# A change to a kernel

A Trainium2 kernel in Tile. Each change is traced through the code before it is run; then its result is given, and at the end why.

## The inputs

From the reference program:

~~~python
D_MODEL = 2048
BATCH = 1
SEQ = 256
DEPTH = 1
EPS = 1e-6
ROPE_THETA = 500000.0
HEAD_DIM = 128
ROPE_DIM = HEAD_DIM // 4
GDN_HEADS = 8
GDN_DK = HEAD_DIM
GDN_DV = HEAD_DIM
GDN_CONV = 4
GDN_CHUNK = 64
NSA_HEADS = 16
NSA_GROUPS = 2
NSA_HPG = NSA_HEADS // NSA_GROUPS
NSA_DK = HEAD_DIM
CMP_LEN = 32
CMP_STRIDE = 16
CMP_HIDDEN = 256
SLC_LEN = 64
SLC_TOPK = 16
WIN = 512
NSA_QBLOCK = 64
PEER_HEADS = 8
PEER_NKEYS = 128
PEER_EXPERTS = PEER_NKEYS * PEER_NKEYS
PEER_QDIM = 256
PEER_TOPK = 16
PEER_TOKBLOCK = 128
GDN_QK_W = GDN_HEADS * GDN_DK
GDN_V_W = GDN_HEADS * GDN_DV
NSA_Q_W = NSA_HEADS * NSA_DK
NSA_KV_W = NSA_GROUPS * NSA_DK
IN_WIDTHS = (GDN_QK_W, GDN_QK_W, GDN_V_W, GDN_V_W, GDN_HEADS, GDN_HEADS,
             NSA_Q_W, NSA_KV_W, NSA_KV_W, NSA_KV_W, NSA_KV_W, NSA_KV_W, NSA_KV_W, 3 * NSA_HEADS,
             D_MODEL, D_MODEL)
D_IN = 2 * GDN_QK_W + 2 * GDN_V_W + 2 * GDN_HEADS + NSA_Q_W + 6 * NSA_KV_W + 3 * NSA_HEADS + 2 * D_MODEL
NEG = -1e30
~~~

The reference program's inputs, by name, type and shape:

~~~text
x: float32 [1, 256, 2048]
c: float32 [1, 2048]
positions: int32 [1, 256]
ada_w: float32 [1, 2048, 12288]
ada_b: float32 [1, 12288]
norm1_w: float32 [1, 2048]
norm2_w: float32 [1, 2048]
w_in: float32 [1, 2048, 11840]
gdn_conv_w: float32 [1, 4, 3072]
gdn_A_log: float32 [1, 8]
gdn_dt_bias: float32 [1, 8]
gdn_norm_w: float32 [1, 128]
cmp_pos_k: float32 [1, 32, 128]
cmp_w1_k: float32 [1, 4096, 256]
cmp_w2_k: float32 [1, 256, 128]
cmp_pos_v: float32 [1, 32, 128]
cmp_w1_v: float32 [1, 4096, 256]
cmp_w2_v: float32 [1, 256, 128]
w_branch_gdn: float32 [1, 1024, 2048]
w_branch_nsa: float32 [1, 2048, 2048]
w_out: float32 [1, 2048, 2048]
peer_wq: float32 [1, 2048, 2048]
peer_keys1: float32 [1, 8, 128, 128]
peer_keys2: float32 [1, 8, 128, 128]
peer_u: float32 [1, 16384, 2048]
peer_v: float32 [1, 16384, 2048]
final_norm_w: float32 [2048]
~~~

## The kernel

This version passes the check below. Parts that the changes do not touch are left out, as marked.

~~~python
from contextlib import ExitStack
import numpy as np
import concourse.bass as bass
from concourse import mybir
F32 = mybir.dt.float32
F32R = mybir.dt.float32r
BF = mybir.dt.bfloat16
I32 = mybir.dt.int32
U32 = mybir.dt.uint32
AF = mybir.ActivationFunctionType
OP = mybir.AluOpType
AX = mybir.AxisListType
PSUM = bass.MemoryType.PSUM
DRAM = bass.MemoryType.DRAM
T = 256
D = 2048
KT = 16
EPS = 1e-6
NEG = -1e30
NHG = 8
NHN = 16
SCALE = 128 ** -0.5
_OFF = {}
# ... lines 24 to 29 left out
def _cols(n, a, w):
    return list(range(_OFF[n] + a, _OFF[n] + a + w))
# ... lines 32 to 44 left out
CHUNKS = _chunks()
WIN_AT = {}
_at = 0
for _n, _c in CHUNKS:
    WIN_AT[_n] = (_at, len(_c))
    _at += D * len(_c)
_CONSTS = {}
# ... lines 52 to 54 left out
    same = ch[:, None] == ch[None, :]
    parts = []
    def add(name, a):
        a = np.asarray(a, np.float32).reshape(128, -1)
        _CONSTS[name] = (sum(p.shape[1] for p in parts), a.shape[1])
        parts.append(a)
# ... lines 61 to 76 left out
    for tb in range(2):
# ... lines 78 to 87 left out
CONSTS = _const_array()
def _ktiled(w, width):
    K, N = w.shape
    return w.reshape(K // 256, 2, 128, N // width, width).transpose(3, 0, 2, 1, 4).reshape(-1)
# ... lines 92 to 114 left out
    d["wg"] = _ktiled(i["w_branch_gdn"][0], 512)
# ... lines 116 to 123 left out
def flat(ap, off, *dims):
    return bass.AP(tensor=ap.tensor, offset=ap.offset + off, ap=[list(x) for x in dims])
DBG = 0
FLY = 4
NMIX = 1
SLACK = 0.2
NAUX = 2
class Stop(Exception):
    pass
class Background:
    def __init__(self, cap, fill, pace):
        self.cap, self.queue, self.active = cap, [], []
        self.fill, self.pace, self.left = fill, pace, pace
        self.now = 0.0
    def add(self, gen):
        self.queue.append(gen)
    def chains(self, dt):
        self.now += dt
        while len(self.active) < self.cap and self.queue:
            self.active.append([self.queue.pop(0), 0.0])
        for task in list(self.active):
            task[1] -= dt
            if task[1] > 0:
                continue
            try:
                task[1] = (next(task[0]) or 0.0) + SLACK
            except StopIteration:
                self.active.remove(task)
    def step(self, dt):
        self.chains(dt)
        self.left -= dt
        if self.left <= 0:
            self.left += self.pace
            self.fill()
    def until(self, test):
        n = 0
        while not test():
            assert self.queue or self.active
            self.chains(0.5)
            n += 1
            if n % 3 == 0:
                self.fill()
        if n and DBG: import sys; print("UNTIL", n * 0.5, sys._getframe(1).f_code.co_name, sys._getframe(2).f_lineno, sys._getframe(1).f_lineno, [t[0].__name__ for t in self.active])
    def drain(self):
        self.until(lambda: not (self.queue or self.active))
class Tokens:
    def __init__(self, n):
        self.n = n
    def take(self, k=1):
        while self.n < k:
            yield
        self.n -= k
    def give(self, k=1):
        self.n += k
def build(nc, tc, A, out, dump=None, stop=None):
    dump = dump or (lambda n, a: None)
    def at(name):
        if stop == name:
            raise Stop()
# ... lines 183 to 191 left out
def _build(nc, tc, A, out, stacks, dump, at, stop_at):
    V, S, G, PE, SP = nc.vector, nc.scalar, nc.gpsimd, nc.tensor, nc.sync
    def stack():
        stacks.append(ExitStack())
        return stacks[-1]
    def pool(st, name, bufs=1, space=None, side=None):
        kw = {}
        if space is not None:
            kw["space"] = space
        if side is not None:
            kw["side"] = side
        return st.enter_context(tc.tile_pool(name=name, bufs=bufs, reuse_waits="tile", **kw))
    LEFT, RIGHT = "left", "right"
    top = stack()
    cst = pool(top, "cst", side=LEFT)
    pss = pool(top, "pss", 8, PSUM)
    dram = pool(top, "dram", 1, DRAM)
    def ps():
        return pss.tile([128, 512], F32, name="ps")
    def act(out, in_, func, bias=0.0, scale=1.0, **kw):
        return S.activation(out, in_, func, bias=bias, scale=scale, **kw)
    def acc2():
        bg.until(lambda: banks.n > 1)
        banks.n -= 2
        return [ps(), ps()]
    bg = Background(8, lambda: next(ada_gen, None), 5.0)
    done = set()
    banks = Tokens(6)
    def wait_for(what):
        while what not in done:
            yield
    def need(*what):
        bg.until(lambda: all(w in done for w in what))
    class Stream:
        def __init__(self, jobs, nraw, nsplit):
            self.st = stack()
            self.raws = pool(self.st, "raws", nraw, side=LEFT)
            self.his = pool(self.st, "his", nsplit, side=LEFT)
            self.los = pool(self.st, "los", nsplit, side=LEFT)
            self.jobs, self.nraw, self.nsplit = jobs, nraw, nsplit
            self.pieces = [(i, hf) for i, j in enumerate(jobs) for hf in range(2 if j[3] else 1)]
            self.raw, self.ready = [], []
            self.got = 0
            self.open_raw = 0
            self.open_cut = 0
            self.held = False
        def load(self):
            while len(self.raw) < len(self.jobs) and self.open_raw < self.nraw:
                src, off, n, _ = self.jobs[len(self.raw)]
                r = self.raws.tile([128, 1024], F32, name="raw")
                SP.dma_start(r[:, :n], flat(src, off, (n, 128), (1, n)))
                self.raw.append(r)
                self.open_raw += 1
        def advance(self, busy):
            self.load()
            while len(self.ready) < len(self.pieces):
                i, hf = self.pieces[len(self.ready)]
                if i >= len(self.raw):
                    break
                n, sp = self.jobs[i][2] // 2, self.jobs[i][3]
                if not sp:
                    self.ready.append((self.raw[i], None))
                    continue
                if self.open_cut + busy >= self.nsplit:
                    break
                r = self.raw[i][:, hf * n:(hf + 1) * n]
                h = self.his.tile([128, 512], F32R, name="whi")
                l = self.los.tile([128, 512], F32R, name="wlo")
                S.copy(h[:, :n], r)
                V.tensor_tensor(l[:, :n], r, h[:, :n], OP.subtract)
                self.ready.append((h, l))
                self.open_cut += 1
                if hf:
                    self.open_raw -= 1
                    self.load()
        def get(self):
            if self.held:
                self.open_raw -= 1
            self.advance(0)
            t = self.ready[self.got]
            self.held = t[1] is None
            if not self.held:
                self.open_cut -= 1
            self.got += 1
            self.advance(0 if self.held else 1)
            return t
        def close(self):
            assert self.got == len(self.pieces)
            self.st.close()
    csp = {}
    c_all, c_com = CONSTS.shape[1], _CONSTS["ones"][0]
    cT = cst.tile([128, KT], F32, name="cT")
    SP.dma_start(cT, A["cT"])
    ccom = cst.tile([128, c_com], F32, name="ccom")
    def C(name):
        o, w = _CONSTS[name]
        return ccom[:, o:o + w] if o < c_com else cfr[:, o - c_com:o - c_com + w]
    ident = C("ident")
    epst = cst.tile([128, 1], F32, name="epst")
    V.memset(epst, EPS)
    mcol = cst.tile([128, 4, KT], F32, name="mcol")
    modr = dram.tile([2, D], F32, name="modr")
    x1d = dram.tile([2, 128, D], F32, name="x1d")
    def jobs_w(src, off, w, kps):
        return [(src, off + kp * 256 * w, 2 * w, True) for kp in kps]
    def jobs_win(n, kps=range(8)):
        off, w = WIN_AT[n]
        return jobs_w(A["w_in"], off, w, kps)
    def jobs_ada(part, kg):
        return [(A["ada_w"], (part * 4 + kg) * D * 512 + kp * 256 * 512, 1024, False) for kp in range(8)]
    SH1, SC1, G1, SH2, SC2, G2 = range(6)
    ADA_LATE = [(part, kg) for part in (G1, SH2, SC2, G2) for kg in range(4)]
    cmp_left = [(A["cw1"], i * 128 * 1024, 1024, False) for i in range(16)]
    FIRST = ("c0", "h0", "h1")
    jobs = []
    for kg in range(5):
        if kg < 4:
            jobs += jobs_ada(SH1, kg) + jobs_ada(SC1, kg)
        if kg:
            for n in FIRST:
                jobs += jobs_win(n, (2 * kg - 2, 2 * kg - 1))
    side = set()
    def jobs_mixed(n, js, fill):
        for kp, j in enumerate(js):
            jobs.append(j)
            if fill and cmp_left:
                side.add((n, kp))
                jobs.append(cmp_left.pop(0))
    HEADS = [f"h{h}" for h in range(2, NHG)] + ["vcvs", "kskw", "vw"]
    COVER_G = ["ma0", "mb0", "ma1"]
    COVER_N = [["mb1"], ["ma2"], ["mb2"], ["ma3", "mb3"]]
    for n in HEADS + COVER_G:
        jobs_mixed(n, jobs_win(n), False)
    for j in range(4):
        for n in [f"nq{j}"] + COVER_N[j]:
            jobs_mixed(n, jobs_win(n), True)
    for j in range(4):
        jobs += jobs_w(A["wg"], j * 1024 * 512, 512, range(4))
        jobs += jobs_w(A["wn"], j * 2048 * 512, 512, range(8))
    for j in range(4):
        jobs += jobs_w(A["wo"], j * 2048 * 512, 512, range(8))
    assert not cmp_left
    stream = Stream(jobs, 4, 6)
    st_a = stack()
    sbp = pool(st_a, "adasb", side=LEFT)
    adabT = sbp.tile([128, 96], F32, name="adabT")
    n2T = sbp.tile([128, KT], F32, name="n2T")
    csb = sbp.tile([128, KT, 32], F32, name="csb")
    st_f = stack()
    cfp = pool(st_f, "cfr", side=LEFT)
    cfr = cfp.tile([128, c_all - c_com], F32, name="cfr")
    n1T = cfp.tile([128, KT], F32, name="n1T")
    cs = cfp.tile([128, KT], F32, name="cs")
# ... lines 345 to 348 left out
    V.tensor_copy(csb, cs[:, :, None].to_broadcast([128, KT, 32]))
    def lhs(tiles):
        return lambda k, tb: tiles[k // 4][:, k % 4, tb * 128:(tb + 1) * 128]
    def dense(accs, lhi, llo, w, kps, last, name=None):
        for kp in kps:
            for k in (2 * kp, 2 * kp + 1):
                h, l = stream.get()
                hs, ls = h[:, :w], l[:, :w]
                for tb in range(2):
                    a = accs[tb][:, :w]
                    PE.matmul(a, lhi(k, tb), hs, start=k == 0, stop=False)
                    PE.matmul(a, lhi(k, tb), ls, start=False, stop=False)
                    PE.matmul(a, llo(k, tb), hs, start=False, stop=k == last)
                    bg.step(3 * w / 2400)
            if (name, kp) in side:
                next(cmp_gen)
    def dense_all(n, lhi, llo, nk, w=512):
        a = acc2()
        dense(a, lhi, llo, w, range(nk // 2), nk - 1, n)
        return a
    def ada_tile(p, kp, r):
        for kk in range(2):
            g = 2 * (kp % 2) + kk
            PE.matmul(p[32 * g:32 * g + 32, :], csb[:, 2 * kp + kk, :], r[:, kk * 512:(kk + 1) * 512],
                      start=kp < 2, stop=kp > 5, tile_position=(0, 32 * g))
    def ada_sum(p):
        sb = sbp.tile([128, 512], F32, name="adas", bufs=1)
        S.copy(sb, p)
        return sb
    def ada_cols(sb, part, kg, at, nT=None):
        pc = ps()
        for db in range(4):
            PE.matmul(pc[:, db:db + 1], sb[:, db * 128:(db + 1) * 128], C("sel"), start=True, stop=True)
        ks = slice(4 * kg, 4 * kg + 4)
        V.tensor_tensor(mcol[:, at, ks], pc[:, 0:4], adabT[:, part * 16 + 4 * kg:part * 16 + 4 * kg + 4], OP.add)
        if nT is not None:
            V.scalar_tensor_tensor(mcol[:, at, ks], mcol[:, at, ks], 1.0, nT[:, ks], op0=OP.add, op1=OP.mult)
    def ada_row(sb, part, kg, at):
        pr = ps()
        PE.matmul(pr[0:1, :], C("selr"), sb, start=True, stop=True)
        S.copy(sb[0:1, :], pr[0:1, :])
        G.dma_start(modr[at:at + 1, kg * 512:(kg + 1) * 512], sb[0:1, :])
    def ada_end(sb, part, kg):
        if part in (G1, G2):
            G.dma_start(sb[1:2, :], flat(A["ada_b"], (part * 4 + kg) * 512, (512, 1), (1, 512)))
            yield 4.0
            ada_row(sb, part, kg, 0 if part == G1 else 1)
        else:
            yield 1.2
            ada_cols(sb, part, kg, 2 if part == SH2 else 3, None if part == SH2 else n2T)
        done.add((part, kg))
    def ada_late():
        js = sum((jobs_ada(*g) for g in ADA_LATE), [])
        raws, got = [], 0
        def load():
            while len(raws) < min(len(js), got + NAUX):
                src, off, n, _ = js[len(raws)]
                r = sbp.tile([128, 1024], F32, name="adar", bufs=NAUX)
                SP.dma_start(r, flat(src, off, (n, 128), (1, n)))
                raws.append(r)
        load()
        yield
        for part, kg in ADA_LATE:
            while banks.n < 1:
                yield
            banks.n -= 1
            p = ps()
            for kp in range(8):
                ada_tile(p, kp, raws[got])
                got += 1
                load()
                if kp < 7:
                    yield
            sb = ada_sum(p)
            banks.give()
            bg.add(ada_end(sb, part, kg))
            yield
    ada_gen = ada_late()
    def ada_until(*parts):
        def test():
            return all((part, kg) in done for part in parts for kg in range(4))
        while not test():
            next(ada_gen, None)
            bg.chains(0.5)
    st_h = stack()
    hp = pool(st_h, "hp", 8, side=RIGHT)
    st_x = stack()
    px = pool(st_x, "px", side=RIGHT)
    xnT = px.tile([128, KT, T], F32, name="xnT")
    x_ts = []
    for tb in range(2):
        x_t = px.tile([128, D], F32, name="x_t", bufs=2)
# ... lines 441 to 445 left out
    def x_task(tb):
        x_t = x_ts[tb]
        sq = px.tile([128, D], F32, name="sq")
        ss = px.tile([128, 2], F32, name="ss", bufs=2)
        act(sq, x_t, AF.Square, accum_out=ss[:, 0:1])
        act(ss[:, 1:2], ss[:, 0:1], AF.Sqrt, bias=epst, scale=1.0 / D)
        V.reciprocal(ss[:, 1:2], ss[:, 1:2])
        V.tensor_scalar(x_t, x_t, ss[:, 1:2], None, op0=OP.mult)
        for k4 in range(4):
            p = ps()
            for k in range(4):
                PE.transpose(p[:, k * 128:(k + 1) * 128], x_t[:, (4 * k4 + k) * 128:(4 * k4 + k + 1) * 128], ident)
            V.tensor_copy(xnT[:, 4 * k4:4 * k4 + 4, tb * 128:(tb + 1) * 128],
                          p.rearrange("p (k t) -> p k t", k=4))
    hhi, hlo = [], []
    c0, h0, h1 = acc2(), acc2(), acc2()
    def h_slice(kg):
        hi = hp.tile([128, 4, T], F32R, name="ht")
        lo = hp.tile([128, 4, T], F32R, name="ht")
        hhi.append(hi)
        hlo.append(lo)
        for k in range(4):
            kk = 4 * kg + k
            h32 = px.tile([128, T], F32, name="h32", bufs=2)
            act(hi[:, k, :], xnT[:, kk, :], AF.Identity, bias=mcol[:, 0, kk:kk + 1], scale=mcol[:, 1, kk:kk + 1])
            V.tensor_scalar(h32, xnT[:, kk, :], mcol[:, 1, kk:kk + 1], mcol[:, 0, kk:kk + 1], op0=OP.mult, op1=OP.add)
            V.tensor_tensor(lo[:, k, :], h32, hi[:, k, :], OP.subtract)
    for kg in range(5):
        if kg < 4:
            for part in (SH1, SC1):
                p = ps()
                for kp in range(8):
                    ada_tile(p, kp, stream.get()[0])
                if kg == 0 and part == SC1:
                    x_task(0)
                    x_task(1)
                sb = ada_sum(p)
                if part == SH1:
                    ada_cols(sb, SH1, kg, 0)
                else:
                    ada_cols(sb, SC1, kg, 1, n1T)
            h_slice(kg)
        if kg:
            for accs, n in ((c0, "c0"), (h0, "h0"), (h1, "h1")):
                dense(accs, lhs(hhi), lhs(hlo), WIN_AT[n][1], (2 * kg - 2, 2 * kg - 1), 15)
    st_x.close()
    def proj(n):
        return dense_all(n, lhs(hhi), lhs(hlo), KT, WIN_AT[n][1])
    st_o = stack()
    oaT = pool(st_o, "oaT", side=RIGHT)
    oah = oaT.tile([128, NHG, T], F32R, name="oah")
    oal = oaT.tile([128, NHG, T], F32R, name="oal")
# ... lines 498 to 500 left out
    sig = per.tile([128, 2, 64], F32, name="sig")
    gates = per.tile([128, 2, NHN, 3], F32, name="gates")
    gnwb = per.tile([128, 128], F32, name="gnwb")
    convw = per.tile([128, 3, 8, 4], F32, name="convw")
    rc = per.tile([128, 2, 32], F32, name="rc")
    rs = per.tile([128, 2, 32], F32, name="rs")
    gg = per.tile([128, 2, 8], F32, name="gg")
    Gc = per.tile([128, 2, 8], F32, name="Gc")
    nGc = per.tile([128, 2, 8], F32, name="nGc")
    gam = per.tile([128, 2, 8], F32, name="gam")
    bgm = per.tile([128, 2, 8], F32, name="bgm")
    ekd = per.tile([128, 2, 8], F32, name="ekd")
    ge = per.tile([128, 4, 8], F32, name="ge")
    kcT = per.tile([128, 2, 2, T], F32, name="kcT")
    beta = sig[:, :, 8:16]
    E = pg.tile([128, 8, 2, 128], F32, name="E")
    def pre_task():
        ab = per.tile([128, 2, 64], F32, name="ab")
        for tb in range(2):
            V.tensor_copy(ab[:, tb, :], c0[tb][:, :64])
        banks.give()
        posi = per.tile([128, 2], I32, name="posi")
        posf = per.tile([128, 2], F32, name="posf")
        dtb = per.tile([128, 8], F32, name="dtb")
        alog = per.tile([128, 8], F32, name="alog")
# ... lines 526 to 532 left out
        for tb in range(2):
# ... lines 534 to 536 left out
        ang = per.tile([128, 2, 2, 16], F32, name="ang")
        rn = per.tile([128, 2, 2, 16], F32, name="rn")
        TWO_PI = 6.283185307179586
        P1, P2, P3 = 6.28125, 0.0019340515136718750, 1.2556659146e-06
        for tb in range(2):
# ... lines 542 to 545 left out
        V.tensor_scalar(rn, rn, 12582912.0, None, op0=OP.add)
        V.tensor_scalar(rn, rn, 12582912.0, None, op0=OP.subtract)
# ... lines 548 to 559 left out
        xa = per.tile([128, 2, 8], F32, name="xa")
        e = per.tile([128, 2, 8], F32, name="e")
        u1 = per.tile([128, 2, 8], F32, name="u1")
        cc = per.tile([128, 2, 8], F32, name="cc")
        lnu = per.tile([128, 2, 8], F32, name="lnu")
# ... lines 565 to 568 left out
        V.tensor_scalar(u1, e, 1.0, None, op0=OP.add)
        act(lnu, u1, AF.Ln)
        yield 2
        V.tensor_scalar(cc, u1, 1.0, None, op0=OP.subtract)
# ... lines 573 to 576 left out
        V.tensor_scalar(xa, xa, 0.0, None, op0=OP.max)
# ... lines 578 to 581 left out
        for tb in range(2):
# ... lines 583 to 609 left out
    def rope(dst, src, tb, n):
        t1 = rp.tile([128, n, 32], F32, name="rt1", bufs=2)
        b = lambda a, s: a[:, tb, None, s].to_broadcast([128, n, 16])
        lo, hi = slice(0, 16), slice(16, 32)
        V.tensor_tensor(t1[:, :, lo], src[:, :, hi], b(rs, lo), OP.mult)
        V.tensor_tensor(t1[:, :, hi], src[:, :, lo], b(rs, hi), OP.mult)
        V.tensor_tensor(dst[:, :, 0:32], src[:, :, 0:32], rc[:, tb, None, :].to_broadcast([128, n, 32]), OP.mult)
        V.tensor_tensor(dst[:, :, 0:32], dst[:, :, 0:32], t1, OP.add)
    def transpose_to(p, src, n):
        for i in range(n):
            PE.transpose(p[:, i * 128:(i + 1) * 128], src[:, i, :], ident)
        return p[:, :n * 128].rearrange("p (n t) -> p n t", n=n)
    def kv_rot(a, o, dst, free):
        rts = []
        for tb in range(2):
            r = rp.tile([128, 2, 128], F32, name="kv_t", bufs=3)
            S.copy(r, a[tb][:, o:o + 256].rearrange("p (g d) -> p g d", g=2))
            rts.append(r)
        banks.give(free)
        yield from wait_for("rope")
        yield 2
        for tb in range(2):
            rope(rts[tb], rts[tb], tb, 2)
        yield 2
        p = ps()
        for tb in range(2):
            pv = transpose_to(p[:, tb * 256:(tb + 1) * 256], rts[tb], 2)
            yield
            V.tensor_copy(dst[:, :, tb * 128:(tb + 1) * 128], pv)
    LV0 = _CONSTS["lev0"][0] - c_com
    tk_in, tk_nz, tk_cv, tk_sq, tk_lv, tk_end = Tokens(2), Tokens(FLY + 1), Tokens(2), Tokens(1), Tokens(2), Tokens(1)
    def gdn_head(h, a):
        yield from tk_in.take()
        yield from tk_nz.take()
        qkv = pg.tile([128, 2, 384], F32, name="qkv", bufs=2)
        nz = pg.tile([128, 2, 128], F32, name="nz", bufs=FLY + 1)
        for tb in range(2):
# ... lines 647 to 655 left out
        cv = pg.tile([128, 3, T], F32, name="cv", bufs=2)
# ... lines 657 to 670 left out
        sq = pg.tile([128, 2, T], F32, name="gsq")
# ... lines 672 to 679 left out
        qk = pg.tile([128, 2, T], F32, name="qk", bufs=FLY)
# ... lines 681 to 686 left out
        for tb in range(2):
# ... lines 688 to 690 left out
        kb = pg.tile([128, 2, 128], F32, name="kb", bufs=FLY)
        vb = pg.tile([128, 2, 128], F32, name="vb", bufs=FLY)
        kd = pg.tile([128, 2, 128], F32, name="kd", bufs=FLY)
        for tb in range(2):
# ... lines 695 to 701 left out
        for tb in range(2):
            ts_ = slice(tb * 128, (tb + 1) * 128)
            PE.matmul(pqk[:, tb], qk[:, 1, ts_], qk[:, :, ts_], start=True, stop=True)
        QKm = pg.tile([128, 2, 128], F32, name="QKm", bufs=FLY)
        L = pg.tile([128, 2, 128], F32, name="L", bufs=FLY)
        for tb in range(2):
# ... lines 708 to 712 left out
        def level(l):
            Cl = pg.tile([128, 2, 128], F32, name="Cl", bufs=4)
            G.tensor_tensor(Cl, L, C(f"lev{l}")[:, None, :].to_broadcast([128, 2, 128]), OP.mult)
            return Cl
# ... lines 717 to 719 left out
        XY = pg.tile([128, 2, 2, 128], F32, name="XY", bufs=3)
# ... lines 721 to 726 left out
        for l in range(1, 6):
# ... lines 728 to 730 left out
            N1 = pg.tile([128, 2, 128], F32, name="N1", bufs=3)
# ... lines 732 to 737 left out
            XN = pg.tile([128, 2, 2, 128], F32, name="XY", bufs=3)
# ... lines 739 to 746 left out
            XY = XN
# ... lines 748 to 751 left out
        for tb in range(2):
            PE.matmul(pw[:, 0, tb], kb[:, tb, :], XY[:, tb, 1], start=True, stop=True)
            PE.matmul(pw[:, 1, tb], XY[:, tb, 1], vb[:, tb, :], start=True, stop=True)
        WT, U = kb, vb
# ... lines 756 to 763 left out
        for n in range(4):
# ... lines 765 to 772 left out
            if n < 3:
                p = ps()
                PE.matmul(p[:, 0:128], kd[r, tb, :], U[r, tb, :], start=True, stop=True)
                new = pg.tile([128, 128], F32, name="st", bufs=4)
# ... lines 777 to 785 left out
        o1 = pg.tile([128, 2, 128], F32, name="o1", bufs=1)
        so = pg.tile([128, 4], F32, name="so", bufs=3)
# ... lines 788 to 794 left out
        o2 = pg.tile([128, 2, 128], F32, name="o2", bufs=1)
        for tb in range(2):
# ... lines 797 to 800 left out
        for tb in range(2):
            V.scalar_tensor_tensor(o2[:, tb, :], o1[:, tb, :], so[:, 2 + tb:3 + tb], nz[:, tb, :],
                                   op0=OP.mult, op1=OP.mult)
        tk_nz.give()
        yield 1.0
        p = ps()
        pv = transpose_to(p, o2, 2).rearrange("p b t -> p (b t)")
        S.copy(oah[:, h, :], pv)
        V.tensor_tensor(oal[:, h, :], pv, oah[:, h, :], OP.subtract)
        tk_end.give()
        done.add(f"o{h}")
    bg.add(pre_task())
    bg.add(kv_rot(c0, 64, kcT[:, 0], 1))
    bg.add(gdn_head(0, h0))
    bg.add(gdn_head(1, h1))
    for h in range(2, NHG):
        a = proj(f"h{h}")
        bg.add(gdn_head(h, a))
    dump("Gc", Gc)
    kT = per.tile([128, 2, 2, T], F32, name="kT")
    vsw = per.tile([128, 2, 2, 2, 128], F32, name="vsw")
    def vcvs_task(a):
        vt = []
        for tb in range(2):
            r = rp.tile([128, 2, 128], F32, name="kv_t", bufs=3)
            S.copy(r, a[tb][:, 0:256].rearrange("p (g d) -> p g d", g=2))
            V.tensor_copy(vsw[:, tb, 0], a[tb][:, 256:512].rearrange("p (g d) -> p g d", g=2))
            vt.append(r)
        banks.give(2)
        yield
        p = ps()
        for tb in range(2):
            pv = transpose_to(p[:, tb * 256:(tb + 1) * 256], vt[tb], 2)
            S.copy(kcT[:, 1, :, tb * 128:(tb + 1) * 128], pv)
        done.add("vc")
    def kskw_task(a):
        for w in range(2):
            yield from kv_rot(a, 256 * w, kT[:, :, w, :], 2 * w)
        done.add("k")
    def vw_task(a):
        for tb in range(2):
            V.tensor_copy(vsw[:, tb, 1], a[tb][:, 0:256].rearrange("p (g d) -> p g d", g=2))
        banks.give(2)
        done.add("vw")
        yield
    mixd = dram.tile([8, 128, 2, 512], F32, name="mixd")
    def mix_task(n, a):
        t = per.tile([128, 2, 512], F32, name="mix", bufs=NMIX)
        for tb in range(2):
            act(t[:, tb, :], a[tb], AF.Sigmoid)
        banks.give(2)
        SP.dma_start(mixd[2 * int(n[2]) + (n[1] == "b")], t)
        yield
    bg.add(vcvs_task(proj("vcvs")))
    bg.add(kskw_task(proj("kskw")))
    bg.add(vw_task(proj("vw")))
    for n in COVER_G:
        bg.add(mix_task(n, proj(n)))
    need("vc", "k", "vw", *[f"o{h}" for h in range(NHG)])
    st_g.close()
    dump("oah", oah)
    dump("oal", oal)
    dump("kT", kT)
    dump("vsw", vsw)
    obT = pool(st_o, "obT", side=RIGHT)
    obh = obT.tile([128, NHN, T], F32R, name="obh")
    obl = obT.tile([128, NHN, T], F32R, name="obl")
    st_n = stack()
    pn = pool(st_n, "pn", side=RIGHT)
    kcm = per.tile([128, 2, 16], F32, name="kcm")
    vcm = per.tile([16, 2, 128], F32, name="vcm")
    st_b = stack()
    pb = pool(st_b, "pb", side=RIGHT)
    cpos = pb.tile([128, 2, 32], F32, name="cpos")
    cw2 = pb.tile([128, 2, 2, 128], F32, name="cw2")
    G.dma_start(cpos, A["cposT"].rearrange("p (a l) -> p a l", a=2))
    G.dma_start(cw2, A["cw2"].rearrange("p (a b d) -> p a b d", a=2, b=2))
    def cmp_task():
        blocks = pb.tile([128, 2, 32, 2, 16], F32, name="blocks")
# ... lines 880 to 900 left out
        hs = pb.tile([128, 256], F32, name="hs")
# ... lines 902 to 905 left out
    def cmp_end(hs):
# ... lines 907 to 910 left out
        ht = pb.tile([128, 2, 2, 2, 16], F32, name="ht_c")
# ... lines 912 to 929 left out
    identb = per.tile([128, 128], BF, name="identb")
    causb = per.tile([128, 256], BF, name="causb")
    V.memset(causb[:, 0:128], 0.0)
    cmpmb = per.tile([128, 2, 16], BF, name="cmpmb")
    V.tensor_copy(identb, ident)
    V.tensor_copy(causb[:, 128:256], C("causal"))
    for tb in range(2):
        V.tensor_copy(cmpmb[:, tb, :], C(f"cmpm{tb}"))
    def q_task(j, a):
        qs = []
        for tb in range(2):
            r = pn.tile([128, 4, 128], F32, name="qs", bufs=2)
            av = a[tb].rearrange("p (h d) -> p h d", h=4)
            act(r, av, AF.Copy, scale=SCALE)
            qs.append(r)
        banks.give(2)
        yield 2
        for tb in range(2):
            rope(qs[tb], qs[tb], tb, 4)
        qT = pn.tile([128, 4, T], F32, name="qT", bufs=2)
        yield 2
        for tb in range(2):
            p = ps()
            pv = transpose_to(p, qs[tb], 4)
            yield
            S.copy(qT[:, :, tb * 128:(tb + 1) * 128], pv)
        yield from wait_for("cmp")
        for i in range(4):
            bg.add(head_task(4 * j + i, qT[:, i, :]))
    pts, tk_h = Tokens(2), Tokens(3)
    def head_task(h, q):
# ... lines 961 to 968 left out
        mb1 = causb[:, None, :].to_broadcast([128, 2, 256])
        PE.matmul(a0, q0, kT[:, g, :, 0:128], start=True, stop=False)
        PE.matmul(a0, identb, mb, start=False, stop=True)
        for tb in range(2):
# ... lines 973 to 976 left out
        PE.matmul(b1, identb, mb1, start=False, stop=True)
        yield
        cc = pA[:, 256:288].rearrange("p (b n) -> p b n", b=2)[:, :, 0:15]
        mx = ph[0].tile([128, 2, 3], F32, name="mx", bufs=3)
        sm = ph[0].tile([128, 2, 3], F32, name="sm", bufs=3)
# ... lines 982 to 984 left out
        P0 = ph[0].tile([128, 2, 128], F32, name="P0", tag="P0", bufs=3)
        P1 = ph[0].tile([128, 2, 256], F32, name="P1", bufs=3)
        Pc = ph[0].tile([128, 2, 16], F32, name="Pc", bufs=3)
        for w in range(2):
            act(P0[:, w, :], a0[:, w, :], AF.Exp, bias=mx[:, 0, 1 + w:2 + w], accum_out=sm[:, 0, 1 + w:2 + w])
        for tb in range(2):
# ... lines 991 to 998 left out
        for tb in range(2):
# ... lines 1000 to 1005 left out
        PT0 = ph[0].tile([128, 2, T], F32, name="PT0", bufs=2)
        PT1 = ph[0].tile([128, 2, 128], F32, name="PT1", bufs=2)
        PTc = ph[0].tile([16, T], F32, name="PTc", bufs=2)
# ... lines 1009 to 1014 left out
        for tb in range(2):
# ... lines 1016 to 1022 left out
        for tb in range(2):
            c = slice(tb * 128, (tb + 1) * 128)
            PE.matmul(po[:, c], vcm[0:15, g, :], PTc[0:15, c], start=True, stop=False)
            for w in range(2):
                PE.matmul(po[:, c], vsw[:, 0, w, g], PT0[:, w, c], start=False, stop=tb == 0 and w == 1)
            if tb:
                for w in range(2):
                    PE.matmul(po[:, c], vsw[:, 1, w, g], PT1[:, w, :], start=False, stop=w == 1)
        S.copy(obh[:, h, :], po)
        V.tensor_tensor(obl[:, h, :], po, obh[:, h, :], OP.subtract)
        pts.give()
        done.add(f"b{h}")
    for j in range(4):
        bg.add(q_task(j, proj(f"nq{j}")))
        for n in COVER_N[j]:
            bg.add(mix_task(n, proj(n)))
# ... lines 1039 to 1045 left out
    yh = yTp.tile([128, KT, T], F32R, name="yh")
    yl = yTp.tile([128, KT, T], F32R, name="yl")
    st_w = stack()
    yw = pool(st_w, "yw", side=RIGHT)
    def oT(t):
        return lambda k, tb: t[:, k, tb * 128:(tb + 1) * 128]
    def to_lhs(p, hi, lo):
        S.copy(hi, p)
        V.tensor_tensor(lo, p, hi, OP.subtract)
    def y_task(j, y):
        yield
        for tb in range(2):
            pv = transpose_to(ps(), y[:, tb, :].rearrange("p (k t) -> p k t", k=4), 4)
            yield
            c = slice(tb * 128, (tb + 1) * 128)
            to_lhs(pv, yh[:, 4 * j:4 * j + 4, c], yl[:, 4 * j:4 * j + 4, c])
    for j in range(4):
        sa = yw.tile([128, 2, 512], F32, name="sa", bufs=2)
        sb = yw.tile([128, 2, 512], F32, name="sb", bufs=2)
        G.dma_start(sa, mixd[2 * j])
        G.dma_start(sb, mixd[2 * j + 1])
        pa = dense_all(f"wg{j}", oT(oah), oT(oal), 8)
        for tb in range(2):
            V.tensor_tensor(sa[:, tb, :], pa[tb], sa[:, tb, :], OP.mult)
        banks.give(2)
        pb = dense_all(f"wn{j}", oT(obh), oT(obl), 16)
        for tb in range(2):
            V.tensor_tensor(sb[:, tb, :], pb[tb], sb[:, tb, :], OP.mult)
            V.tensor_tensor(sb[:, tb, :], sa[:, tb, :], sb[:, tb, :], OP.add)
        banks.give(2)
        bg.add(y_task(j, sb))
    bg.drain()
    ada_until(G1)
# ... lines 1079 to 1085 left out
    x1 = xp.tile([128, 2, D], F32, name="x1")
    g1b = xp.tile([128, D], F32, name="g1b")
    G.dma_start(g1b, flat(modr, 0, (0, 128), (1, D)))
    ss1 = xp.tile([128, 2, 4], F32, name="ss1")
    for j in range(4):
        c = slice(512 * j, 512 * j + 512)
        xr = xp.tile([128, 2, 512], F32, name="xr", bufs=2)
        G.dma_start(xr, A["x"][:, :, c].rearrange("b p d -> p b d"))
        po = dense_all(f"wo{j}", oT(yh), oT(yl), 16)
        for tb in range(2):
# ... lines 1096 to 1113 left out
    stream = Stream(jobs2, 4, 4)
    r1 = xp.tile([128, 2], F32, name="r1")
    V.tensor_reduce(r1, ss1, axis=AX.X, op=OP.add)
# ... lines 1117 to 1120 left out
    h2h = [hp.tile([128, 4, T], F32R, name="ht") for _ in range(4)]
    h2l = [hp.tile([128, 4, T], F32R, name="ht") for _ in range(4)]
    for k2 in range(8):
# ... lines 1124 to 1128 left out
        for i in range(2):
# ... lines 1130 to 1132 left out
            h32 = xp.tile([128, T], F32, name="h32b", bufs=2)
# ... lines 1134 to 1143 left out
    JU = 82
    def half_A():
        return pA_.tile([128, 64, T], F32, name="Aj", tag="Aj")
# ... lines 1147 to 1149 left out
    def tmp(n, dt=F32):
        nonlocal taken
        o = taken
        taken += n
        assert taken <= 64 * T
        return (scr if dt is F32 else scr.bitcast(dt))[:, o:o + n]
# ... lines 1156 to 1170 left out
    ijg = sp.tile([128, 3, T], F32, name="ijg")
    glo = sp.tile([128, T], F32, name="glo")
    MIN = -3.0e38
    def top16(val, idx, src, copy):
        V.max(out=val[:, 0:8], in_=src)
        V.max_index(out=idx[:, 0:8], in_max=val[:, 0:8], in_values=src)
        V.match_replace(out=copy, in_to_replace=val[:, 0:8], in_values=src, imm_value=MIN)
        V.max(out=val[:, 8:16], in_=copy)
        V.max_index(out=idx[:, 8:16], in_max=val[:, 8:16], in_values=copy)
# ... lines 1180 to 1203 left out
        V.tensor_scalar(au, posu, 4, None, op0=OP.logical_shift_right)
        V.tensor_copy(af[:, 0], au)
        V.tensor_scalar(au, posu, 15, None, op0=OP.bitwise_and)
        V.tensor_copy(af[:, 1], au)
        yield 2.0
        for tb in range(2):
# ... lines 1210 to 1221 left out
        for tb in range(2):
# ... lines 1223 to 1227 left out
        V.tensor_reduce(sm, gw, axis=AX.X, op=OP.add)
# ... lines 1229 to 1241 left out
    def stat256(p, h, l, k0, n):
        for k in range(n):
            kk = k0 + k
            w, wl_ = h[:, k * 128:(k + 1) * 128], l[:, k * 128:(k + 1) * 128]
            a, b = h2h[kk // 4][:, kk % 4, :], h2l[kk // 4][:, kk % 4, :]
            PE.matmul(p, w, a, start=kk == 0, stop=False)
            PE.matmul(p, w, b, start=False, stop=False)
            PE.matmul(p, wl_, a, start=False, stop=kk == 15)
            bg.step(0.32)
# ... lines 1251 to 1259 left out
    def onehot_task(name, j0, j1, pace):
# ... lines 1261 to 1264 left out
        start, steps = bg.now, 0
        def pause():
            nonlocal steps
            steps += 1
            return max(start + steps * pace / 2 - bg.now - SLACK, 0.0)
        def make(t0):
            oi = sp.tile([128, nt, 128], BF, name="oi", bufs=2)
            oj = sp.tile([128, nt, JU], F32, name="oj", bufs=2)
            ol = sp.tile([128, nt, JU], BF, name="ol", bufs=2)
# ... lines 1274 to 1286 left out
        def products(t0):
            oi, oj, ol = ones.pop(t0)
            p = ps()
            for t in range(nt):
                for i, m in enumerate((oj[:, t, :n, 1], oj[:, t, :n, 0], ol[:, t, :n])):
                    PE.matmul(p[:, n * t:n * t + n], oi[:, t, :], m, start=i == 0, stop=i == 2)
            sums[t0] = p
        def times(t0):
            pv = sums.pop(t0)[:, 0:nt * n].rearrange("p (t j) -> p j t", t=nt)
            for q in range(2):
                a, b = max(j0, 64 * q), min(j1, 64 * q + 64)
                if a < b:
                    x = act_by[q][:, a - 64 * q:b - 64 * q, t0:t0 + nt]
                    V.tensor_tensor(x, x, pv[:, a - j0:b - j0], OP.mult)
# ... lines 1301 to 1326 left out
    x1l = [[hp.tile([128, 1024], F32, name="ht") for tb in range(2)] for _ in range(2)]
    g2b = [hp.tile([128, 1024], F32, name="ht") for _ in range(2)]
    fwb = [hp.tile([128, 1024], F32, name="ht") for _ in range(2)]
    ssf = sp.tile([128, 2, 4], F32, name="ssf")
    for half in range(2):
        c = slice(1024 * half, 1024 * half + 1024)
        for tb in range(2):
# ... lines 1334 to 1336 left out
    def w_split(j):
        a = act_by[j // 64][:, j % 64, :]
        wh = sp.tile([128, T], F32R, name="wh", bufs=2)
        wl_ = sp.tile([128, T], F32R, name="wl", bufs=2)
        S.copy(wh, a)
        V.tensor_tensor(wl_, a, wh, OP.subtract)
        return wh, wl_
    def last_task(half, accs):
        for tb in range(2):
            for c in range(2):
                cs_ = slice(512 * c, 512 * c + 512)
                t = accs[tb][c]
                V.tensor_tensor(t, t, g2b[half][:, cs_], OP.mult)
                V.tensor_tensor(x1l[half][tb][:, cs_], x1l[half][tb][:, cs_], t, OP.add)
                act(t, x1l[half][tb][:, cs_], AF.Square, accum_out=ssf[:, tb, 2 * half + c:2 * half + c + 1])
                yield 1.5
# ... lines 1353 to 1375 left out
    rf = sp.tile([128, 2], F32, name="rf")
    V.tensor_reduce(rf, ssf, axis=AX.X, op=OP.add)
# ... lines 1378 to 1380 left out
        for tb in range(2):
# ... lines 1382 to 1385 left out
def kernel(**inputs):
    import concourse.bacc as bacc
    import concourse.tile as tile
    from concourse.bass_utils import run_bass_kernel_spmd
    arrays = layout({n: np.asarray(a) for n, a in inputs.items()})
    nc = bacc.Bacc("TRN2", target_bir_lowering=False, num_devices=1)
    A = {n: nc.dram_tensor(n, a.shape, mybir.dt.from_np(a.dtype), kind="ExternalInput").ap() for n, a in arrays.items()}
    out = nc.dram_tensor("out", (2, 128, D), F32, kind="ExternalOutput").ap()
    with tile.TileContext(nc) as tc:
        build(nc, tc, A, out)
    r = run_bass_kernel_spmd(nc, [arrays], core_ids=[0])
    return r.results[0]["out"].reshape(1, T, D)
~~~

## The check

Each version is built for the chip and then run in the instruction-level simulator with its race detector on. The run must end, and the outputs must be finite and agree with the reference within bounds. A version can fail by a data race, a semaphore race, a deadlock, NaN or inf, wrong values, a read of memory that it has not written, or a refusal by the build. The simulator fills memory that was never written with NaN and refuses most reads of bytes that still belong to an earlier tile. Tile gives a tile its slot at its first write; tiles of one tag take their slots in the order in which the code first writes them, while other ready work may be reordered; a deadlock over slots is found when the kernel is built.

## Change 1, to the kernel above

~~~diff
--- before.py
+++ after.py
@@ -214,7 +214,7 @@
         bg.until(lambda: banks.n > 1)
         banks.n -= 2
         return [ps(), ps()]
-    bg = Background(8, lambda: next(ada_gen, None), 5.0)
+    bg = Background(8, lambda: "first" in done and next(ada_gen, None), 5.0)
     done = set()
     banks = Tokens(6)
     def wait_for(what):
@@ -235,6 +235,7 @@
             self.open_raw = 0
             self.open_cut = 0
             self.held = False
+            self.hold = False
         def load(self):
             while len(self.raw) < len(self.jobs) and self.open_raw < self.nraw:
                 src, off, n, _ = self.jobs[len(self.raw)]
@@ -252,7 +253,7 @@
                 if not sp:
                     self.ready.append((self.raw[i], None))
                     continue
-                if self.open_cut + busy >= self.nsplit:
+                if self.hold or self.open_cut + busy >= self.nsplit:
                     break
                 r = self.raw[i][:, hf * n:(hf + 1) * n]
                 h = self.his.tile([128, 512], F32R, name="whi")
@@ -302,14 +303,27 @@
     SH1, SC1, G1, SH2, SC2, G2 = range(6)
     ADA_LATE = [(part, kg) for part in (G1, SH2, SC2, G2) for kg in range(4)]
     cmp_left = [(A["cw1"], i * 128 * 1024, 1024, False) for i in range(16)]
-    FIRST = ("c0", "h0", "h1")
-    jobs = []
-    for kg in range(5):
-        if kg < 4:
-            jobs += jobs_ada(SH1, kg) + jobs_ada(SC1, kg)
-        if kg:
-            for n in FIRST:
-                jobs += jobs_win(n, (2 * kg - 2, 2 * kg - 1))
+    PART = ["ma0", "mb0", "ma1", "mb1", "ma2"]
+    FIRST = [PART[0], "c0", PART[1], "h0"] + PART[2:]
+    jobs = jobs_ada(SH1, 0) + jobs_ada(SC1, 0)
+    order = []
+    for s in range(3):
+        us = jobs_ada(SH1, s + 1) + jobs_ada(SC1, s + 1)
+        steps = [(s, n, kp) for n in FIRST for kp in (2 * s, 2 * s + 1)]
+        for i, (_, n, kp) in enumerate(steps):
+            order.append(steps[i])
+            jobs += jobs_win(n, (kp,))
+            k = min(16, -(-(i + 1) * 16 // (len(steps) - 3))) if i < len(steps) - 3 else 0
+            k -= 16 - len(us)
+            for _ in range(max(k, 0)):
+                order.append("ada")
+                jobs.append(us.pop(0))
+            if i >= len(steps) - 3:
+                order.append("ada")
+        assert not us
+    for n in ("c0", "h0"):
+        order += [(3, n, 6), (3, n, 7)]
+        jobs += jobs_win(n, (6, 7))
     side = set()
     def jobs_mixed(n, js, fill):
         for kp, j in enumerate(js):
@@ -317,16 +331,19 @@
             if fill and cmp_left:
                 side.add((n, kp))
                 jobs.append(cmp_left.pop(0))
-    HEADS = [f"h{h}" for h in range(2, NHG)] + ["vcvs", "kskw", "vw"]
-    COVER_G = ["ma0", "mb0", "ma1"]
-    COVER_N = [["mb1"], ["ma2"], ["mb2"], ["ma3", "mb3"]]
+    HEADS = [f"h{h}" for h in range(1, NHG)] + ["vcvs", "kskw", "vw"]
+    COVER_G = PART + ["mb2"]
+    COVER_N = [["ma3"], ["mb3", "wg0"], ["wg1", "wg2"], ["wg3"]]
+    def jobs_of(n):
+        if n[:2] == "wg":
+            return jobs_w(A["wg"], int(n[2]) * 1024 * 512, 512, range(4))
+        return jobs_win(n, (6, 7) if n in PART else range(8))
     for n in HEADS + COVER_G:
-        jobs_mixed(n, jobs_win(n), False)
+        jobs_mixed(n, jobs_of(n), False)
     for j in range(4):
         for n in [f"nq{j}"] + COVER_N[j]:
-            jobs_mixed(n, jobs_win(n), True)
+            jobs_mixed(n, jobs_of(n), True)
     for j in range(4):
-        jobs += jobs_w(A["wg"], j * 1024 * 512, 512, range(4))
         jobs += jobs_w(A["wn"], j * 2048 * 512, 512, range(8))
     for j in range(4):
         jobs += jobs_w(A["wo"], j * 2048 * 512, 512, range(8))
@@ -349,14 +366,14 @@
     V.tensor_copy(csb, cs[:, :, None].to_broadcast([128, KT, 32]))
     def lhs(tiles):
         return lambda k, tb: tiles[k // 4][:, k % 4, tb * 128:(tb + 1) * 128]
-    def dense(accs, lhi, llo, w, kps, last, name=None):
+    def dense(accs, lhi, llo, w, kps, first, last, name=None):
         for kp in kps:
             for k in (2 * kp, 2 * kp + 1):
                 h, l = stream.get()
                 hs, ls = h[:, :w], l[:, :w]
                 for tb in range(2):
                     a = accs[tb][:, :w]
-                    PE.matmul(a, lhi(k, tb), hs, start=k == 0, stop=False)
+                    PE.matmul(a, lhi(k, tb), hs, start=k == first, stop=False)
                     PE.matmul(a, lhi(k, tb), ls, start=False, stop=False)
                     PE.matmul(a, llo(k, tb), hs, start=False, stop=k == last)
                     bg.step(3 * w / 2400)
@@ -364,7 +381,7 @@
                 next(cmp_gen)
     def dense_all(n, lhi, llo, nk, w=512):
         a = acc2()
-        dense(a, lhi, llo, w, range(nk // 2), nk - 1, n)
+        dense(a, lhi, llo, w, range(nk // 2), 0, nk - 1, n)
         return a
     def ada_tile(p, kp, r):
         for kk in range(2):
@@ -399,7 +416,7 @@
         done.add((part, kg))
     def ada_late():
         js = sum((jobs_ada(*g) for g in ADA_LATE), [])
-        raws, got = [], 0
+        raws, got, last = [], 0, None
         def load():
             while len(raws) < min(len(js), got + NAUX):
                 src, off, n, _ = js[len(raws)]
@@ -419,6 +436,9 @@
                 load()
                 if kp < 7:
                     yield
+            while last and last not in done:
+                yield
+            last = part, kg
             sb = ada_sum(p)
             banks.give()
             bg.add(ada_end(sb, part, kg))
@@ -458,7 +478,7 @@
             V.tensor_copy(xnT[:, 4 * k4:4 * k4 + 4, tb * 128:(tb + 1) * 128],
                           p.rearrange("p (k t) -> p k t", k=4))
     hhi, hlo = [], []
-    c0, h0, h1 = acc2(), acc2(), acc2()
+    c0, h0 = acc2(), acc2()
     def h_slice(kg):
         hi = hp.tile([128, 4, T], F32R, name="ht")
         lo = hp.tile([128, 4, T], F32R, name="ht")
@@ -470,25 +490,58 @@
             act(hi[:, k, :], xnT[:, kk, :], AF.Identity, bias=mcol[:, 0, kk:kk + 1], scale=mcol[:, 1, kk:kk + 1])
             V.tensor_scalar(h32, xnT[:, kk, :], mcol[:, 1, kk:kk + 1], mcol[:, 0, kk:kk + 1], op0=OP.mult, op1=OP.add)
             V.tensor_tensor(lo[:, k, :], h32, hi[:, k, :], OP.subtract)
-    for kg in range(5):
-        if kg < 4:
-            for part in (SH1, SC1):
-                p = ps()
-                for kp in range(8):
-                    ada_tile(p, kp, stream.get()[0])
-                if kg == 0 and part == SC1:
-                    x_task(0)
-                    x_task(1)
-                sb = ada_sum(p)
-                if part == SH1:
+            stream.hold = False
+            if k:
+                stream.advance(0)
+    def ada_front(kg):
+        sb = None
+        for part in (SH1, SC1):
+            p = ps()
+            for kp in range(8):
+                ada_tile(p, kp, stream.get()[0])
+                if part == SC1 and kp == 0:
                     ada_cols(sb, SH1, kg, 0)
-                else:
-                    ada_cols(sb, SC1, kg, 1, n1T)
-            h_slice(kg)
-        if kg:
-            for accs, n in ((c0, "c0"), (h0, "h0"), (h1, "h1")):
-                dense(accs, lhs(hhi), lhs(hlo), WIN_AT[n][1], (2 * kg - 2, 2 * kg - 1), 15)
+                yield
+            sb = ada_sum(p)
+        yield
+        ada_cols(sb, SC1, kg, 1, n1T)
+        yield
+        h_slice(kg)
+        yield
+    stream.hold = True
+    for i, _ in enumerate(ada_front(0)):
+        if i == 9:
+            x_task(0)
+            x_task(1)
+    pt = {n: px.tile([128, 2, 512], F32, name="pt_" + n) for n in PART}
+    partd = dram.tile([len(PART), 128, 2, 512], F32, name="partd")
+    u_gen = None
+    for step in order:
+        if step == "ada":
+            next(u_gen)
+            continue
+        sl, n, kp = step
+        if n == FIRST[0] and kp == 2 * sl:
+            u_gen = ada_front(sl + 1)
+        if n in PART:
+            if kp == 2 * sl:
+                a = acc2()
+            dense(a, lhs(hhi), lhs(hlo), 512, (kp,), 4 * sl, 4 * sl + 3)
+            if kp % 2:
+                for tb in range(2):
+                    if sl == 0:
+                        (S.copy if tb else V.tensor_copy)(pt[n][:, tb, :], a[tb])
+                    else:
+                        V.tensor_tensor(pt[n][:, tb, :], pt[n][:, tb, :], a[tb], OP.add)
+                banks.give(2)
+                if sl == 2:
+                    G.dma_start(partd[PART.index(n)], pt[n])
+        else:
+            dense(c0 if n == "c0" else h0, lhs(hhi), lhs(hlo), WIN_AT[n][1], (kp,), 0, 15)
     st_x.close()
+    done.add("first")
+    def oT(t):
+        return lambda k, tb: t[:, k, tb * 128:(tb + 1) * 128]
     def proj(n):
         return dense_all(n, lhs(hhi), lhs(hlo), KT, WIN_AT[n][1])
     st_o = stack()
@@ -812,8 +865,7 @@
     bg.add(pre_task())
     bg.add(kv_rot(c0, 64, kcT[:, 0], 1))
     bg.add(gdn_head(0, h0))
-    bg.add(gdn_head(1, h1))
-    for h in range(2, NHG):
+    for h in range(1, NHG):
         a = proj(f"h{h}")
         bg.add(gdn_head(h, a))
     dump("Gc", Gc)
@@ -844,18 +896,40 @@
         done.add("vw")
         yield
     mixd = dram.tile([8, 128, 2, 512], F32, name="mixd")
-    def mix_task(n, a):
+    tk_mix = Tokens(NMIX)
+    def cover(n):
+        bg.until(lambda: tk_mix.n > 0)
+        tk_mix.n -= 1
         t = per.tile([128, 2, 512], F32, name="mix", bufs=NMIX)
-        for tb in range(2):
-            act(t[:, tb, :], a[tb], AF.Sigmoid)
+        at = mixd[2 * int(n[2]) + (n[1] == "b")]
+        if n[0] == "w":
+            G.dma_start(t, at)
+            a = dense_all(n, oT(oah), oT(oal), 8)
+        elif n in PART:
+            G.dma_start(t, partd[PART.index(n)])
+            a = acc2()
+            dense(a, lhs(hhi), lhs(hlo), 512, (6, 7), 12, 15)
+        else:
+            a = proj(n)
+        bg.add(mix_task(n, a, t, at))
+    def mix_task(n, a, t, at):
+        for tb in range(2):
+            if n[0] == "w":
+                V.tensor_tensor(t[:, tb, :], t[:, tb, :], a[tb], OP.mult)
+            elif n in PART:
+                V.tensor_tensor(t[:, tb, :], t[:, tb, :], a[tb], OP.add)
+        if n[0] == "m":
+            for tb in range(2):
+                act(t[:, tb, :], t[:, tb, :] if n in PART else a[tb], AF.Sigmoid)
         banks.give(2)
-        SP.dma_start(mixd[2 * int(n[2]) + (n[1] == "b")], t)
+        S.dma_start(at, t)
+        tk_mix.give()
         yield
     bg.add(vcvs_task(proj("vcvs")))
     bg.add(kskw_task(proj("kskw")))
     bg.add(vw_task(proj("vw")))
     for n in COVER_G:
-        bg.add(mix_task(n, proj(n)))
+        cover(n)
     need("vc", "k", "vw", *[f"o{h}" for h in range(NHG)])
     st_g.close()
     dump("oah", oah)
@@ -1035,7 +1109,7 @@
     for j in range(4):
         bg.add(q_task(j, proj(f"nq{j}")))
         for n in COVER_N[j]:
-            bg.add(mix_task(n, proj(n)))
+            cover(n)
     bg.drain()
     dump("obh", obh)
     dump("obl", obl)
@@ -1047,8 +1121,6 @@
     yl = yTp.tile([128, KT, T], F32R, name="yl")
     st_w = stack()
     yw = pool(st_w, "yw", side=RIGHT)
-    def oT(t):
-        return lambda k, tb: t[:, k, tb * 128:(tb + 1) * 128]
     def to_lhs(p, hi, lo):
         S.copy(hi, p)
         V.tensor_tensor(lo, p, hi, OP.subtract)
@@ -1064,10 +1136,6 @@
         sb = yw.tile([128, 2, 512], F32, name="sb", bufs=2)
         G.dma_start(sa, mixd[2 * j])
         G.dma_start(sb, mixd[2 * j + 1])
-        pa = dense_all(f"wg{j}", oT(oah), oT(oal), 8)
-        for tb in range(2):
-            V.tensor_tensor(sa[:, tb, :], pa[tb], sa[:, tb, :], OP.mult)
-        banks.give(2)
         pb = dense_all(f"wn{j}", oT(obh), oT(obl), 16)
         for tb in range(2):
             V.tensor_tensor(sb[:, tb, :], pb[tb], sb[:, tb, :], OP.mult)
~~~

### Trace

1. The diff, hunk by hunk.
- The `fill` lambda is gated on `"first" in done`; `Stream` gains `hold`, tested where pieces are cut.
- Job order: `PART` (5 chunks) and `FIRST` (7 chunks), the `order` list, `h1` moved to `HEADS`, wg jobs moved to `COVER_N`.
- `dense` takes `first`; `dense_all` passes 0.
- `ada_late` waits for `last`, which concerns tag `adas`, bufs=1.
- `h1` banks are dropped. `h_slice` releases `hold` and cuts pieces. `ada_front` is a generator. `pt` (5 x 4 KiB in px) and DRAM tile `partd` are new.
- `cover`, `tk_mix` and the new `mix_task` use tag `mix`; the store moves from SP to ACT.
- `oT` moves up, and the wg product leaves the final loop.

2. Do the `ada` entries fit the generator? `steps` has 7*2 = 14 entries. For i=0, ceil(16/11)=2 jobs are popped; at i=5, ceil(96/11)=9 in total; at i=10, 16. At i=11..13, k = 0-16, so nothing is popped and one bare `"ada"` is appended each time. That gives 19 calls of `next(u_gen)`. `ada_front` yields 8+8+1+1+1 = 19 times, so `StopIteration` is never raised. Call 19 runs `h_slice(s+1)`, after the last step of slice s and before slice s+1 reads `hhi[s+1]`.

3. Do jobs and gets keep one order? The first 16 jobs serve `ada_front(0)`. Each `dense(...,(kp,),...)` makes two gets, the two halves of one split job; each of calls 1..16 makes one get of an unsplit job. The tail is c0 kp 6,7, then h0 kp 6,7, in both lists. After it come h1..h7, vcvs, kskw, vw, the five PART chunks with (6,7), and mb2 with 8. The second loop is nq0, ma3, nq1, mb3, wg0, nq2, wg1, wg2, nq3, wg3, matched by `proj` and `cover`. The last loops read only wn, then wo. The 16 cmp jobs sit in nq0 and ma3 (8+8), and both reach `dense` with their names, so `next(cmp_gen)` still runs 16 times and takes each one. The streams agree.

4. Can `hold` leave `self.ready[self.got]` missing? The first 16 pieces are unsplit and do not test `hold`. Get 16 only stops at piece 17. `h_slice(0)` clears `hold` at k=0 before any split get. Later, `advance(0)` in `h_slice` may raise `open_cut` to 6 beside the last piece gotten. That piece's matmuls are already written in the code, so the seventh `whi` waits only on earlier work. No cycle forms there.

5. Accumulation flags. A PART chunk in slice 1 runs kp 2,3, hence k 4..7, with first=4 and last=7: start at k=4, stop on the third product at k=7. Slice 2 covers 8..11 and `cover` covers 12..15 with (12,15). `pt` is copied in slice 0 and added to in slices 1 and 2, so k 0..15 is counted once. c0 and h0 use 0,15 over kp 0..7 and open once. On the Trainium skill's PSUM page a starting matmul clears written bits over its bank and quadrants; each accumulator is its own [128,512] F32 tile of one bank, so interleaved PART, c0 and ada matmuls do not clear one another.

6. Banks in the front. c0 and h0 take 4 tokens and one PART pair takes 2, reaching 0; `banks.give(2)` follows the evacuation lines. Untracked are `p` for ada and `pc` in `ada_cols`. At SC1 kp=0 both live: at most 4+2+1+1 = 8, which the pool has. Could a ninth be needed? After `ada_sum` of SC1, `p` has its last reader before the next `pc`. `x_task` runs at i==9 with only `p` live beside its own tile, since c0 and h0 are unwritten then. The count closes. The gated fill keeps a late ada bank out.

7. `adas` with one slot. In the front, SH1's sb is read by `ada_cols` at SC1 kp=0, and `ada_sum` for SC1 comes after kp=7. `ada_cols(SC1)` comes before the next front's `ada_sum`. In the late part `sb` is read by `ada_end`, which may be written later; the new loop holds `ada_sum` until `done` has the previous tuple. Can that wait hang while holding one bank token? `ada_end` only yields times and then adds to `done`; `until` and `ada_until` both call `chains`. It does not ask for a token, so it finishes once active.

8. Space. `pt` adds 20 KiB. px is about 16 (xnT) + 16 (x_t) + 8 (sq) + 2 (h32) + 20 = 62 KiB; hp 32; stream 16+12+12 = 40; adasb about 13. That is about 147 KiB plus `per`, and cst and cfr, whose widths are left out. The usable figure is about 208 KiB on the Trainium skill's SBUF page; some 60 KiB remain for those three.

9. `partd`. Each index is written by `G.dma_start(partd[...], pt[n])` at sl==2, kp=5, before `st_x.close()`, and read under the same index in `cover`. Both sides are accesses to a tracked DRAM tile, so the read waits for the landed write. Every index 0..4 is written before it is read.

10. `mixd` and wg. For wg0, `2*int(n[2]) + (n[1]=="b")` is 0, the slot of ma0; for wg3 it is 6, that of ma3. Has the mix task that writes slot 6 been emitted before wg3 loads it? `cover` takes the only `tk_mix` token, which is returned after `S.dma_start(at, t)`, so every earlier mix store is in the code first. The store back to the same slot follows its load through `t`. The final loop loads slot 2j as the finished product and adds it after scaling sb by `pb`, the same formula as before. wg reads oah and oal, complete after `need(... o{h})`; COVER_G holds no wg.

11. Can `bg.until(lambda: tk_mix.n > 0)` stall? The holder is the previous `mix_task`, queued already. Before COVER_G, active heads progress without main work. In the NSA part `q_task(0)` waits for "cmp", which needs ma3's `cmp_gen` calls; before them `cover("ma3")` needs only mb2's task. Q task 0 occupies one of 8 places. `cmp_end` and parts of `head_task` are left out, but no printed cycle appears.

12. Operands. `V.tensor_tensor(t, t, a[tb])` has one PSUM input; slice 0 copies PSUM to SBUF on ACT and VectorE from two different tiles. The plain F32 store from ACT is a legal queue use. `oT`, `PART`, `partd` and `tk_mix` are bound before use, and the function `at` is only shadowed locally.

13. Weighing. No fault was followed to a failure. The riskiest new access is the wg load of `mixd`, closed by the single `tk_mix` token returned after the store; next is the 8-bank bound at SC1 kp=0, closed by `ada_sum` preceding the next `pc`. Remaining doubt lies in changed background timing against left-out tasks. The forecast is a pass.

Verdict before the run: it passes the check (chance of passing: 84 in 100).

### Result

The version passed the check.

## Why change 1 passed

A near version deadlocked:

~~~text
DeadlockException: Deadlock detected!
Tile adas_10514 (needed by I-10515, InstTensorCopy from kernel.py::393) is waiting for a slot of tag 'adas' (without tag= or offset=, a tile's tag is its name) of pool 'adasb' (bufs=1); all of that tag's slots are held by adas_10482.
Tile raw_10686 (needed by I-10687, InstDMACopy from kernel.py::243) is waiting for a slot of tag 'raw' (without tag= or offset=, a tile's tag is its name) of pool 'raws' (bufs=4); all of that tag's slots are held by raw_10670, raw_10672, raw_10674, raw_10676.
If the tiles on a line above must be live at the same time, raise bufs= for their tag or give some of them another tag.
[cut]
~~~

From that version to this one:

~~~diff
--- before.py
+++ after.py
@@ -417,5 +417,5 @@
     def ada_late():
         js = sum((jobs_ada(*g) for g in ADA_LATE), [])
-        raws, got = [], 0
+        raws, got, last = [], 0, None
         def load():
             while len(raws) < min(len(js), got + NAUX):
@@ -437,4 +437,7 @@
                 if kp < 7:
                     yield
+            while last and last not in done:
+                yield
+            last = part, kg
             sb = ada_sum(p)
             banks.give()
~~~

The easiest place to break is tag `adas`, which has `bufs=1`. `ada_sum(p)` writes a new `adas` tile, but the last reads of the previous one are emitted later by `ada_end`. That task is added with `bg.add`, may queue behind eight active tasks, and then yields 4.0 or 1.2. `fill` can meanwhile drive `ada_late` through its next eight tiles.

The added lines close this. `while last and last not in done: yield` holds `ada_sum` until `done.add((part, kg))`, which follows every read of the old `sb`. Code order then always has the readers first. The wait can end, because `ada_end` takes no token and `bg.until` keeps calling `chains`.

The near version differs only in lacking these lines. Its message has `adas_10514` waiting while `adas_10482` holds the single slot. The copy needs that slot, whose release needs reads written after the copy. Likely the pending ACT copy also blocked the later `whi` copies, so the four raw tiles stayed held and `raw_10686` waited.

The deciding rule, from the message and the code: with one slot, an old tile's last reader that is held up behind the next tile's first write can never free the slot, so here it must be emitted before that write. The earlier kernel has the same unguarded `ada_sum`; likely only its background timing kept the order. A build deadlock gives no program, so nothing reaches a chip.

The trace in hindsight. The forecast was right. Step 7 decided it: it found the one-slot `adas`, the late reader in `ada_end` and the loop that waits for `done`, though step 13 ranked the `mixd` load and the bank count as riskier. Recounted: 19 generator calls against 19 yields; at most 4+2+1+1 = 8 banks; 62+32+40+13 = 147 KiB. Step 7's "finishes once active" left open whether `ada_end` always gets one of the eight places; the pass settles that for this schedule, as it does the space that step 8 could not total and the background progress of step 11. Steps 8 and 11 rested partly on left-out lines.

To carry over. When a change alters how often background generators advance, check for every one-slot tag that the task holding the old tile's last read is emitted before the code that first writes the next tile, by a test and not by timing.
